# A change to a kernel

A Trainium2 kernel in Tile for eight cores. Each change is traced through the code before it is run; then its result is given, and at the end why.

## The inputs

From the reference program:

~~~python
D_MODEL = 1024
BATCH = 1
SEQ = 1024
DEPTH = 1
CHUNK = 64
D_SHORT = D_MODEL
D_CONF = D_MODEL
SHORT_K = 3
CONF_K = 31
D_FF = -(-8 * D_MODEL // (3 * 256)) * 256
N_MOD = 6
EPS = 1e-6
LN_EPS = 1e-5
SPLITS = (D_SHORT, 2 * D_SHORT, 3 * D_SHORT,
          3 * D_SHORT + D_CONF, 3 * D_SHORT + 2 * D_CONF,
          3 * D_SHORT + 2 * D_CONF + D_MODEL)
D_IN = 3 * D_SHORT + 2 * D_CONF + 2 * D_MODEL
kernel_name = 'hybrid_shortconv_conformer_gated_block'
_drawn_inputs = setup_float32
def setup_float32(seed: int = 0) -> dict:
    key = jax.random.key(0)
    ks = jax.random.split(key, 20)
    n = jax.random.normal
    d = D_MODEL
    return {
        'x': n(ks[0], (BATCH, SEQ, d), jnp.float32),
        'c': n(ks[1], (BATCH, d), jnp.float32),
        'w_ada': n(ks[2], (DEPTH, d, N_MOD * d), jnp.float32) * (0.5 * d ** -0.5),
        'b_ada': n(ks[3], (DEPTH, N_MOD * d), jnp.float32) * 0.02,
        'norm_mix_g': 1.0 + 0.05 * n(ks[4], (DEPTH, d), jnp.float32),
        'w_in': n(ks[5], (DEPTH, d, D_IN), jnp.float32) * d ** -0.5,
        'conv_short_w': n(ks[6], (DEPTH, SHORT_K, D_SHORT), jnp.float32) * SHORT_K ** -0.5,
        'w_short_out': n(ks[7], (DEPTH, D_SHORT, d), jnp.float32) * D_SHORT ** -0.5,
        'conv_conf_w': n(ks[8], (DEPTH, CONF_K, D_CONF), jnp.float32) * CONF_K ** -0.5,
        'conv_conf_b': n(ks[9], (DEPTH, D_CONF), jnp.float32) * 0.02,
        'conf_ln_g': 1.0 + 0.05 * n(ks[10], (DEPTH, D_CONF), jnp.float32),
        'conf_ln_b': n(ks[11], (DEPTH, D_CONF), jnp.float32) * 0.02,
        'w_conf_out': n(ks[12], (DEPTH, D_CONF, d), jnp.float32) * D_CONF ** -0.5,
        'w_o': n(ks[13], (DEPTH, d, d), jnp.float32) * d ** -0.5,
        'norm_ffn_g': 1.0 + 0.05 * n(ks[14], (DEPTH, d), jnp.float32),
        'w_ffn_in': n(ks[15], (DEPTH, d, 2 * D_FF), jnp.float32) * d ** -0.5,
        'w_ffn_out': n(ks[16], (DEPTH, D_FF, d), jnp.float32) * D_FF ** -0.5,
        'final_norm_g': 1.0 + 0.05 * n(ks[17], (d,), jnp.float32),
    }
def setup_float32(seed=0):
    import zlib
    import numpy as np
    out = dict(_drawn_inputs(seed))
    spreads = {}
    factors = {'norm_mix_g': 3.012,
     'conv_conf_b': 25.169,
     'conf_ln_g': 46.514,
     'conf_ln_b': 64.0,
     'norm_ffn_g': 4.231}
    for name, (base, spread) in spreads.items():
        noise = np.random.default_rng([zlib.crc32(name.encode()), seed]).standard_normal(out[name].shape)
        drawn = base * np.exp(spread * noise) if base else spread * noise
        out[name] = __import__('jax').numpy.asarray(drawn.astype(out[name].dtype))
    for name, factor in factors.items():
        out[name] = (out[name] * factor).astype(out[name].dtype)
    return out
def setup_inputs():
    return {k: jnp.asarray(v).astype(jnp.bfloat16) for k, v in setup_float32(0).items()}
~~~

## The kernel

This version passes the check below. Lines that stand in the diff are not repeated here, as marked.

~~~python
import numpy as np
import ml_dtypes
from concourse import mybir, bass
from concourse.libnrt import get_dma_mask_from_physical
from concourse.libnrt import logical_to_physical_core_id
AF = mybir.ActivationFunctionType
ALU = mybir.AluOpType
BF = mybir.dt.bfloat16
F32 = mybir.dt.float32
N8 = 8
D = 1024
FF = 2816
HF = FF // 2
NF = HF // 128
EPS = 1e-6
LN_EPS = 1e-5
HALO = 32
W = HALO + 256
UW = W + 4
def input_shard_spec():
    every = ("core_a", "core_b", "hbm")
    return {
        "w_ada": (None, every, None),
        "c": (None, every),
        "conv_conf_b": (None, "hbm"),
        "conv_short_w": (None, None, "hbm"),
        "conv_conf_w": (None, None, "hbm"),
        "w_o": (None, "hbm", None),
        "w_ffn_out": (None, "hbm", None),
    }
def bits(mask):
    return bin(mask).count("1")
def kernel(tc, ins, outs):
    nc = tc.nc
    out = outs[0]
    x = ins["x"][0]
    ident_np = np.zeros((128, 160), dtype=ml_dtypes.bfloat16)
    ident_np[:, :128] = np.eye(128)
    for s in range(4):
        ident_np[32 * s:32 * s + 32, 128:] = np.eye(32)
    mask_np = np.ones((8, 128), dtype=np.float32)
    mask_np[0:2] = 0.0
    consts = nc.inline_tensor(ident_np, name="consts")
    masks = nc.inline_tensor(mask_np, name="masks")
    ud = nc.dram_tensor("ud", [512, UW], BF)
    gpid = nc.partition_id()
    pid = nc.sync.partition_id()
    par = pid % 2
    q = pid // 2
    ppid = nc.gpsimd.partition_id()
# ... lines 51 to 71 stand in the diff
        mr1 = rowt[96:104, 0:2048]
        vr = T([128, 4, 256], BF, "vr")
        yr = T([128, 4, 256], BF, "yr")
        rp = [T([128, 1024], BF, f"rp{t}") for t in range(2)]
# ... lines 76 to 85 stand in the diff
            cc.wait_inc(sem, 16, acquire=[dst])
        hist = []
        def after(a, b):
            tc.add_manual_dep(a.ins, b.ins.name, mybir.DependencyInfo(mybir.DependencyClass.Sync, mybir.DependencyReason.DATA), reason="order")
        def wload(dst, src, depth=2):
            i = nc.sync.dma_start(out=dst, in_=src)
            if len(hist) >= depth:
                after(i, hist[-depth])
            hist.append(i)
            return i
        wada = ins["w_ada"][0]
        wa1 = T([128, 2048], BF, "wa1")
# ... lines 98 to 103 stand in the diff
        nc.sync.dma_start(out=xh[:], in_=x[bass.ds((q * 256 + 992) % 1024, 32), :])
        r128 = lambda ap: ap.rearrange("(r c) -> r c", c=128)
        ct = T([128, 160], BF, "ct")
        nc.scalar.dma_start(out=ct[:], in_=consts[:, :])
        ident = ct[:, :128]
        eye32 = ct[:, 128:160]
        NV = 96
# ... lines 111 to 119 stand in the diff
            nc.gpsimd.dma_start(out=vecs[r0:r0 + 4, :], in_=r128(ins[n_][0, bass.ds(owno, 512)]))
# ... lines 121 to 146 stand in the diff
        load_in(0)
        load_in(5)
        load_in(6)
        ow = par * 512
        so = (1 - par) * 512
        def load_half(name):
            t = wp.tile([128, 8, 512], BF, name="w" + name, tag="w")
            src = ins[name][0]
            wload(t[:, 0:4, :], src[bass.ds(ow, 512), bass.ds(ow, 512)].rearrange("(k p) e -> p k e", p=128))
            wload(t[:, 4:8, :], src[bass.ds(so, 512), bass.ds(ow, 512)].rearrange("(k p) e -> p k e", p=128))
            return t
        w_short = load_half("w_short_out")
        w_conf = load_half("w_conf_out")
        w_o = wp.tile([128, 4, 1024], BF, name="wo", tag="w")
        for i in range(2):
# ... lines 162 to 187 stand in the diff
                    ms1w = nc.scalar.copy(ms1[:, lo:lo + 512], p[0:1, 512:1024])
# ... lines 189 to 220 stand in the diff
            tb = mmt([128, 3, W], BF, "tb")
            for i, k in enumerate(kg):
                ks = slice(k * 128, k * 128 + 128)
                nc.tensor.transpose(tb[:, i, 0:32], xnh[:, ks], ident[0:32, 0:32])
                nc.tensor.transpose(tb[:, i, 32:160], xn[:, 0, ks], ident)
                nc.tensor.transpose(tb[:, i, 160:288], xn[:, 1, ks], ident)
            tbs.append((kg, tb))
# ... lines 228 to 237 stand in the diff
        for kg, tb in tbs:
            for i, k in enumerate(kg):
                if k % 2:
                    nc.vector.tensor_scalar(out=hT[:, k], in0=tb[:, i], scalar1=G1[:, k:k + 1], scalar2=sh1[:, k:k + 1], op0=ALU.mult, op1=ALU.add)
                else:
                    nc.scalar.activation(hT[:, k], tb[:, i], AF.Identity, scale=G1[:, k:k + 1], bias=sh1[:, k:k + 1])
        nc.vector.tensor_scalar(out=hT[:, :, 0:HALO], in0=hT[:, :, 0:HALO], scalar1=mask[:, 0:1], scalar2=None, op0=ALU.mult)
        def proj(j, t, lo):
            p = mmt([128, 512], F32, f"p{j}_{t}")
            n = W - lo
# ... lines 248 to 265 stand in the diff
                lo = h * 1024 + i * 512
                nc.tensor.matmul(p[0:1, i * 512:i * 512 + 512], cs[:], wa2[:, lo:lo + 512], start=True, stop=True)
            if h % 2:
                nc.vector.tensor_copy(ms2[:, h * 1024:h * 1024 + 1024], p[0:1, :])
            else:
                nc.scalar.copy(ms2[:, h * 1024:h * 1024 + 1024], p[0:1, :])
        inc2 = cc.remote_dma_broadcast_einops(mr2[:], ms2[:], remote_sem=s_m2, repeat="R o n -> S (R o) n")
        cc.wait_inc(s_m2, inc2, acquire=[mr2[:]])
        cv = T([128, 4, 258], BF, "cv")
        for t in range(4):
            pc = proj(1, t, 30)
            pv = proj(2, t, 30)
            csb = wk.tile([128, 258], F32, name="csb", tag="csb")
            nc.scalar.copy(csb[:], pc)
            nc.vector.tensor_tensor(out=cv[:, t], in0=pv, in1=csb[:], op=ALU.mult)
        c3 = T([128, 4, 256], F32, "c3")
        for t in range(4):
            w3 = lambda k: vT[:, 68 + 4 * k + t:69 + 4 * k + t]
            nc.vector.tensor_scalar(out=c3[:, t], in0=cv[:, t, 0:256], scalar1=w3(0), scalar2=None, op0=ALU.mult)
            for k in (1, 2):
                nc.vector.scalar_tensor_tensor(out=c3[:, t], in0=cv[:, t, k:k + 256], scalar=w3(k), in1=c3[:, t], op0=ALU.mult, op1=ALU.add)
        ya = T([128, 4, 256], BF, "ya")
        for t in range(4):
# ... lines 289 to 308 stand in the diff
            for j in range(8):
                for gg in range(4):
                    g = t * 4 + gg
                    nc.tensor.matmul(p[32 * gg:32 * gg + 32, 0:256], CW[:, g * 8 + j, :], U4[:, g, 2 + 4 * j:258 + 4 * j], start=(j == 0), stop=(j == 7))
# ... lines 313 to 324 stand in the diff
        st_ = mmt([128, 2, 256], F32, "stats")
        for t in range(8):
            nc.tensor.matmul(st_[:, 0], ones[:], (v if t < 4 else vr)[:, t % 4], start=(t == 0), stop=(t == 7))
        for t in range(8):
            nc.tensor.matmul(st_[:, 1], ones[:], vsq[:, t], start=(t == 0), stop=(t == 7))
        mu = T([128, 256], BF, "mu")
        nc.scalar.copy(mu[:], st_[:, 0])
        m2 = T([128, 256], F32, "m2")
        nc.scalar.activation(m2[:], st_[:, 0], AF.Square)
        var = T([128, 256], F32, "var")
        nc.vector.scalar_tensor_tensor(out=var[:], in0=st_[:, 1], scalar=LN_EPS, in1=m2[:], op0=ALU.add, op1=ALU.subtract)
# ... lines 336 to 346 stand in the diff
            for i, src in enumerate((v, vr)):
                zi = z[:, 4 * i:4 * i + 4, hs]
                nc.vector.tensor_tensor(out=zi, in0=src[:, :, hs], in1=mub, op=ALU.subtract)
# ... lines 350 to 410 stand in the diff
                if k % 2:
                    nc.vector.tensor_scalar(out=h2T[:, k, hs], in0=tb[:, k], scalar1=G2[:, k:k + 1], scalar2=sh2[:, k:k + 1], op0=ALU.mult, op1=ALU.add)
                else:
                    nc.scalar.activation(h2T[:, k, hs], tb[:, k], AF.Identity, scale=G2[:, k:k + 1], bias=sh2[:, k:k + 1])
            for m in range(6):
                nf = 2 if m < 5 else 1
                p = mmt([128, 2, 256], F32, f"ff{h}{m}")
                for ab in range(2):
                    for f in range(nf):
                        for k in range(8):
                            nc.tensor.matmul(p[:, ab, f * 128:f * 128 + 128], wf[m][:, k, ab * 256 + f * 128:ab * 256 + f * 128 + 128], h2T[:, k, hs], start=(k == 0), stop=(k == 7))
                sa_ = wk.tile([128, 256], BF, name="sil", tag="sil")
# ... lines 423 to 465 stand in the diff
~~~

## The check

Each version is built for the chip and then run in the instruction-level simulator with its race detector on. The run must end, and the outputs must be finite and agree with the reference within bounds. A version can fail by a data race, a semaphore race, a deadlock, NaN or inf, wrong values, a read of memory that it has not written, or a refusal by the build. The simulator fills memory that was never written with NaN and refuses most reads of bytes that still belong to an earlier tile. Tile gives a tile its slot at its first write; tiles of one tag take their slots in the order in which the code first writes them, while other ready work may be reordered; a deadlock over slots is found when the kernel is built.

## Change 1, to the kernel above

~~~diff
--- before.py
+++ after.py
@@ -51,21 +51,23 @@
     tpid = nc.tensor.partition_id()
     vpid = nc.vector.partition_id()
     import contextlib
+    ENG = mybir.EngineType
     with contextlib.ExitStack() as st:
         sb = st.enter_context(tc.sbuf_pool(name="sb", bufs=1))
-        wp = st.enter_context(tc.sbuf_pool(name="wp", bufs=10))
+        wp = st.enter_context(tc.sbuf_pool(name="wp", bufs=11))
         wk = st.enter_context(tc.sbuf_pool(name="wk", bufs=2))
         ps = st.enter_context(tc.psum_pool(name="ps", bufs=4))
         pa2 = st.enter_context(tc.psum_pool(name="pa2", bufs=2))
         share = {"U4": "A", "x1": "A", "CW": "B", "hm": "B", "cw": "C", "pp": "C", "bgr": "C", "cw2": "I", "h2T": "hT",
-                 "wa1": "G", "z": "G", "xn": "H", "zs": "H", "vsq": "I", "fin": "I", "c3": "J", "xa": "J", "mx": "u", "sa": "cv", "ob": "xnh", "e4": "xh", "ms1": "ms2", "mr1": "mr1"}
+                 "wa1": "G", "z": "G", "xn": "H", "zs": "H", "vsq": "I", "fin": "I", "c3": "J", "xa": "J",
+                 "mx": "u", "sa": "cv", "ob": "xnh", "e4": "xh"}
         def T(shape, dt, name):
             return sb.tile(shape, dt, name=name, tag=share.get(name, name))
         def mmt(shape, dt, name):
             return ps.tile(shape, dt, name=name, tag="mm")
         def acct(name):
             return pa2.tile([128, 1024], F32, name=name, tag="acc")
-        rowt = T([128, 4096], F32, "rowt")
+        rowt = T([128, 4096], BF, "rowt")
         ms2 = rowt[0:1, :]
         mr2 = rowt[32:40, :]
         ms1 = rowt[64:65, 0:2048]
@@ -76,10 +78,14 @@
         re4 = T([128, 1024], BF, "re4")
         gather = T([128, 8, 1024], BF, "gather")
         recvs = [mr1, mr2, vr, yr, rp[0], rp[1], re4, gather]
-        cc = st.enter_context(tc.collective(replica_groups=[list(range(8))], shared_outs=[r[:] for r in recvs], sems=8))
-        s_m1, s_m2, s_v, s_y, s_p0, s_p1, s_e4, s_out = cc.sems
+        cc = st.enter_context(tc.collective(replica_groups=[list(range(8))], shared_outs=[r[:] for r in recvs], sems=14))
+        s_m1, s_m2, s_v, s_y, s_p00, s_p01, s_p10, s_p11, s_e0, s_e1, s_o0, s_o1, s_o2, s_o3 = cc.sems
+        s_p = [[s_p00, s_p01], [s_p10, s_p11]]
+        s_e = [s_e0, s_e1]
+        s_o = [s_o0, s_o1, s_o2, s_o3]
+        st.enter_context(tc.manual_schedule(engines={ENG.PE, ENG.Pool}))
         def to_sib(dst, src, sem):
-            for arm in tc.SwitchCoreId([mybir.EngineType.Pool], n=128):
+            for arm in tc.SwitchCoreId([ENG.Pool], n=128):
                 pa = arm.pa
                 cc.remote_dma(dst, src, remote_sem=sem, pid=pa.pnc ^ 1, routing_id=pa.rid,
                               dma_engine_mask=get_dma_mask_from_physical(pa.phys, pa.phys ^ 1))
@@ -98,6 +104,7 @@
         nc.sync.dma_start(out=wa1[:], in_=wada[:, 0:2048])
         cT = T([128, 1], BF, "cT")
         nc.scalar.dma_start(out=cT[:], in_=ins["c"].rearrange("o p -> p o"))
+        nc.scalar.preload_act_table(AF.Silu)
         xt = T([128, 2, 1024], BF, "xt")
         nc.sync.dma_start(out=xt[:], in_=x[bass.ds(q * 256, 256), :].rearrange("(t p) d -> p t d", p=128))
         xh = T([32, 1024], BF, "xh")
@@ -111,9 +118,17 @@
         vecs = T([NV, 128], BF, "vecs")
         nc.scalar.dma_start(out=vecs[0:48, :], in_=r128(ins["b_ada"][0]))
         nc.scalar.dma_start(out=vecs[48:56, :], in_=r128(ins["norm_mix_g"][0]))
-        nc.scalar.dma_start(out=vecs[56:64, :], in_=r128(ins["norm_ffn_g"][0]))
-        nc.scalar.dma_start(out=vecs[64:68, :], in_=r128(ins["conv_conf_b"][0]))
-        nc.scalar.dma_start(out=vecs[68:80, :], in_=ins["conv_short_w"][0].rearrange("k (t c) -> (k t) c", c=128))
+        w_in = ins["w_in"][0].rearrange("(k p) (j e) -> p k j e", p=128, j=7)
+        wseg = {}
+        def load_in(j, pieces=2):
+            t = wp.tile([128, 8, 512], BF, name=f"win{j}", tag="w")
+            n = 8 // pieces
+            wseg[j] = t
+            return [wload(t[:, i * n:(i + 1) * n, :], w_in[:, i * n:(i + 1) * n, j, bass.ds(par * 512, 512)]) for i in range(pieces)]
+        w3a, w3b = load_in(3)
+        nc.sync.dma_start(out=vecs[56:64, :], in_=r128(ins["norm_ffn_g"][0]))
+        nc.sync.dma_start(out=vecs[64:68, :], in_=r128(ins["conv_conf_b"][0]))
+        nc.sync.dma_start(out=vecs[68:80, :], in_=ins["conv_short_w"][0].rearrange("k (t c) -> (k t) c", c=128))
         sibo = (1 - ppid % 2) * 512
         owno = (ppid % 2) * 512
         for n_, r0 in (("conf_ln_g", 80), ("conf_ln_b", 88)):
@@ -121,26 +136,27 @@
             nc.gpsimd.dma_start(out=vecs[r0 + 4:r0 + 8, :], in_=r128(ins[n_][0, bass.ds(sibo, 512)]))
         mask = T([128, 1], F32, "mask")
         nc.gpsimd.dma_start(out=mask[:], in_=masks[bass.ds(ppid, 1), :].rearrange("o p -> p o"))
+        mhalf = T([128, 1], F32, "mhalf")
+        nc.gpsimd.memset(mhalf[:], -0.5)
+        ones = T([128, 128], BF, "ones")
+        nc.gpsimd.memset(ones[:], 1.0 / 1024.0)
+        u = T([128, 4, UW], BF, "u")
+        nc.gpsimd.memset(u[:, :, W:], 0.0)
         cw = T([8, 4, 512], BF, "cw")
-        nc.gpsimd.memset(cw[:], 0.0)
+        dz = T([128, 512], BF, "dz")
+        nc.vector.memset(dz[:], 0.0)
+        nc.vector.memset(cw[:], 0.0)
+        one8 = T([128, 128], BF, "one8")
+        nc.vector.memset(one8[:], 1.0)
         cwsrc = ins["conv_conf_w"][0]
         nc.scalar.dma_start(out=cw[0:7, :, :], in_=cwsrc[0:28, :].rearrange("(j s) c -> j s c", s=4))
         nc.scalar.dma_start(out=cw[7:8, 0:3, :], in_=cwsrc[28:31, :].unsqueeze(0))
         bgr = T([1, 2, 1024], BF, "bgr")
-        nc.scalar.dma_start(out=bgr[:, 0], in_=ins["b_ada"][:, 2048:3072])
-        nc.scalar.dma_start(out=bgr[:, 1], in_=ins["b_ada"][:, 5120:6144])
-        w_in = ins["w_in"][0].rearrange("(k p) (j e) -> p k j e", p=128, j=7)
-        wseg = {}
-        def load_in(j, pieces=2):
-            t = wp.tile([128, 8, 512], BF, name=f"win{j}", tag="w")
-            n = 8 // pieces
-            r = [wload(t[:, i * n:(i + 1) * n, :], w_in[:, i * n:(i + 1) * n, j, bass.ds(par * 512, 512)]) for i in range(pieces)]
-            wseg[j] = t
-            return r
-        w3a, w3b = load_in(3)
         load_in(4)
         load_in(1)
         load_in(2)
+        nc.sync.dma_start(out=bgr[:, 0], in_=ins["b_ada"][:, 2048:3072])
+        nc.sync.dma_start(out=bgr[:, 1], in_=ins["b_ada"][:, 5120:6144])
         wa2 = wp.tile([128, 4096], BF, name="wa2", tag="w")
         wload(wa2[:, 0:2048], wada[:, 2048:4096])
         wload(wa2[:, 2048:4096], wada[:, 4096:6144])
@@ -162,26 +178,34 @@
             wload(w_o[:, 2 * i:2 * i + 2], ins["w_o"][0, 256 * i:256 * i + 256, :].rearrange("(k p) e -> p k e", p=128))
         fgr = T([128, 1024], BF, "fgr")
         wload(fgr[:], ins["final_norm_g"][:].partition_broadcast(128))
-        dz = T([128, 512], BF, "dz")
-        nc.vector.memset(dz[:], 0.0)
-        ones8 = T([8, 128], BF, "ones8")
-        nc.vector.memset(ones8[:], 1.0)
-        one8 = T([128, 1], F32, "one8")
-        nc.vector.memset(one8[:], 1.0)
+        wfi = ins["w_ffn_in"][0].rearrange("(k p) e -> p k e", p=128)
+        wf = []
+        for m in range(6):
+            n = 256 if m < 5 else 128
+            t = wp.tile([128, 8, 512], BF, name=f"wfi{m}", tag="w")
+            wload(t[:, :, 0:n], wfi[:, :, bass.ds(par * HF + m * 256, n)])
+            wload(t[:, :, 256:256 + n], wfi[:, :, bass.ds(par * HF + (FF + m * 256), n)])
+            wf.append(t)
+        wfo = []
+        for m in range(3):
+            n = 4 if m < 2 else 3
+            t = wp.tile([128, 4, 1024], BF, name=f"wfo{m}", tag="w")
+            for r in range(0, n, 2):
+                e = min(r + 2, n)
+                wload(t[:, r:e], ins["w_ffn_out"][0, (m * 4 + r) * 128:(m * 4 + e) * 128, :].rearrange("(k p) e -> p k e", p=128))
+            wfo.append(t)
         def warm(n):
             p = mmt([128, 512], F32, "warm")
             for i in range(n):
                 nc.tensor.matmul(p[:], dz[:, 0:128], dz[:], start=True, stop=True)
-        sg = T([128, 1], F32, "sg")
-        nc.scalar.activation(sg[:], cT[:], AF.Sigmoid)
         cs = T([128, 1], BF, "cs")
-        nc.vector.tensor_mul(cs[:], cT[:], sg[:])
-        warm(7)
+        nc.scalar.activation(cs[:], cT[:], AF.Silu)
+        warm(6)
         for h in range(2):
             p = acct(f"mp{h}")
             for i in range(2):
-                nc.tensor.matmul(p[0:1, i * 512:i * 512 + 512], cs[:], wa1[:, h * 1024 + i * 512:h * 1024 + i * 512 + 512], start=True, stop=True)
                 lo = h * 1024 + i * 512
+                nc.tensor.matmul(p[0:1, i * 512:i * 512 + 512], cs[:], wa1[:, lo:lo + 512], start=True, stop=True)
                 if i == 0:
                     nc.vector.tensor_copy(ms1[:, lo:lo + 512], p[0:1, 0:512])
                 else:
@@ -189,32 +213,24 @@
         after(w3b, ms1w)
         inc1 = cc.remote_dma_broadcast_einops(mr1[:], ms1[:], remote_sem=s_m1, repeat="R o n -> S (R o) n")
         cc.wait_inc(s_m1, inc1, acquire=[mr1[:]])
-        warm(8)
+        xn = T([128, 2, 1024], BF, "xn")
+        xnh = T([32, 1024], BF, "xnh")
+        ssq = T([128, 3], F32, "ssq")
+        rstd = T([128, 3], F32, "rstd")
+        for i, (src, dst, n) in enumerate(((xt[:, 0], xn[:, 0], 128), (xt[:, 1], xn[:, 1], 128), (xh[:], xnh[:], 32))):
+            junk = wk.tile([128, 1024], BF, name="junk", tag="junk")
+            if i == 1:
+                nc.vector.scalar_tensor_tensor(out=junk[:n], in0=src, scalar=1.0 / 1024.0, in1=src, op0=ALU.mult, op1=ALU.mult, accum_out=ssq[:n, i:i + 1])
+            else:
+                nc.scalar.activation(junk[:n], src, AF.Square, scale=1.0 / 32.0, accum_out=ssq[:n, i:i + 1])
+            nc.vector.tensor_scalar(out=rstd[:n, i:i + 1], in0=ssq[:n, i:i + 1], scalar1=EPS, scalar2=None, op0=ALU.add)
+            nc.gpsimd.tensor_tensor(out=rstd[:n, i:i + 1], in0=rstd[:n, i:i + 1], in1=mhalf[:n], op=ALU.pow)
+            nc.vector.tensor_scalar(out=dst, in0=src, scalar1=rstd[:n, i:i + 1], scalar2=None, op0=ALU.mult)
+        warm(6)
         vt = mmt([128, NV], BF, "vt")
         nc.tensor.transpose(vt[:], vecs[:], ident[0:NV, 0:NV])
         vT = T([128, NV], F32, "vT")
         nc.vector.tensor_copy(vT[:], vt[:])
-        cw2 = T([8, 16, 4, 32], BF, "cw2")
-        nc.gpsimd.tensor_copy(cw2[:], cw[:].rearrange("j s (g c) -> j g s c", c=32))
-        cwp = mmt([128, 16, 8], F32, "cwp")
-        for g in range(16):
-            nc.tensor.matmul(cwp[:, g, :], cw2[:, g].rearrange("j s c -> j (s c)"), ident[0:8, 0:8], start=True, stop=True)
-        cwT = T([128, 128], BF, "cwT")
-        nc.vector.tensor_copy(cwT[:], cwp[:].rearrange("p g j -> p (g j)"))
-        CW = T([128, 128, 32], BF, "CW")
-        nc.gpsimd.tensor_tensor(out=CW[:], in0=cwT[:].unsqueeze(2).to_broadcast([128, 128, 32]), in1=eye32.unsqueeze(1).to_broadcast([128, 128, 32]), op=ALU.mult)
-        xn = T([128, 2, 1024], BF, "xn")
-        xnh = T([32, 1024], BF, "xnh")
-        mhalf = T([128, 1], F32, "mhalf")
-        nc.gpsimd.memset(mhalf[:], -0.5)
-        ssq = T([128, 3], F32, "ssq")
-        rstd = T([128, 3], F32, "rstd")
-        for i, (src, dst, n) in enumerate(((xt[:, 0], xn[:, 0], 128), (xt[:, 1], xn[:, 1], 128), (xh[:], xnh[:], 32))):
-            junk = wk.tile([128, 1024], BF, name="junk", tag="junk")
-            nc.scalar.activation(junk[:n], src, AF.Square, scale=1.0 / 32.0, accum_out=ssq[:n, i:i + 1])
-            nc.gpsimd.tensor_scalar(out=rstd[:n, i:i + 1], in0=ssq[:n, i:i + 1], scalar1=EPS, scalar2=None, op0=ALU.add)
-            nc.gpsimd.tensor_tensor(out=rstd[:n, i:i + 1], in0=rstd[:n, i:i + 1], in1=mhalf[:n], op=ALU.pow)
-            nc.vector.tensor_scalar(out=dst, in0=src, scalar1=rstd[:n, i:i + 1], scalar2=None, op0=ALU.mult)
         hT = T([128, 8, W], BF, "hT")
         tbs = []
         for kg in ((0, 1, 2), (3, 4, 5), (6, 7)):
@@ -228,10 +244,10 @@
         def mod_cols(mr, p0, lo, sh, G, bsh, bsc, gcol):
             mt = mmt([128, 16], F32, "mt")
             for r in range(16):
-                nc.tensor.matmul(mt[:, r:r + 1], mr[:, lo + r * 128:lo + r * 128 + 128], one8[p0:p0 + 8, :], start=True, stop=True)
-            nc.vector.tensor_tensor(out=sh[:], in0=mt[:, 0:8], in1=vT[:, bsh:bsh + 8], op=ALU.add)
+                nc.tensor.matmul(mt[:, r:r + 1], mr[:, lo + r * 128:lo + r * 128 + 128], one8[p0:p0 + 8, 0:1], start=True, stop=True)
             nc.vector.scalar_tensor_tensor(out=G[:], in0=mt[:, 8:16], scalar=1.0, in1=vT[:, bsc:bsc + 8], op0=ALU.add, op1=ALU.add)
             nc.vector.tensor_tensor(out=G[:], in0=G[:], in1=vT[:, gcol:gcol + 8], op=ALU.mult)
+            nc.vector.tensor_tensor(out=sh[:], in0=mt[:, 0:8], in1=vT[:, bsh:bsh + 8], op=ALU.add)
         sh1 = T([128, 8], F32, "sh1")
         G1 = T([128, 8], F32, "G1")
         mod_cols(mr1, 96, 0, sh1, G1, 0, 8, 48)
@@ -248,18 +264,25 @@
             for k in range(8):
                 nc.tensor.matmul(p[:, :n], wseg[j][:, k, t * 128:t * 128 + 128], hT[:, k, lo:], start=(k == 0), stop=(k == 7))
             return p[:, :n]
-        u = T([128, 4, UW], BF, "u")
-        nc.gpsimd.memset(u[:, :, W:], 0.0)
         for t in range(4):
             pv = proj(3, t, 0)
             pg = proj(4, t, 0)
             sgl = wk.tile([128, W], F32, name="sgl", tag="sgl")
-            nc.scalar.activation(sgl[:], pg, AF.Sigmoid)
-            nc.vector.tensor_tensor(out=u[:, t, :W], in0=pv, in1=sgl[:], op=ALU.mult)
+            nc.scalar.activation(sgl[:], pg, AF.Tanh, scale=0.5)
+            nc.vector.scalar_tensor_tensor(out=u[:, t, :W], in0=sgl[:], scalar=1.0, in1=pv, op0=ALU.add, op1=ALU.mult)
         nc.scalar.dma_start(out=ud[:, :].rearrange("(t p) m -> p t m", p=128), in_=u[:])
         U4 = T([128, 16, W], BF, "U4")
         for s in range(4):
             nc.scalar.dma_start(out=U4[32 * s:32 * s + 32], in_=ud[:, s:s + W].rearrange("(g c) m -> c g m", c=32))
+        cw2 = T([8, 16, 4, 32], BF, "cw2")
+        nc.gpsimd.tensor_copy(cw2[:], cw[:].rearrange("j s (g c) -> j g s c", c=32))
+        cwp = mmt([128, 16, 8], F32, "cwp")
+        for g in range(16):
+            nc.tensor.matmul(cwp[:, g, :], cw2[:, g].rearrange("j s c -> j (s c)"), ident[0:8, 0:8], start=True, stop=True)
+        cwT = T([128, 128], BF, "cwT")
+        nc.vector.tensor_scalar(out=cwT[:], in0=cwp[:].rearrange("p g j -> p (g j)"), scalar1=0.5, scalar2=None, op0=ALU.mult)
+        CW = T([128, 128, 32], BF, "CW")
+        nc.gpsimd.tensor_tensor(out=CW[:], in0=cwT[:].unsqueeze(2).to_broadcast([128, 128, 32]), in1=eye32.unsqueeze(1).to_broadcast([128, 128, 32]), op=ALU.mult)
         for h in range(4):
             p = acct(f"mq{h}")
             for i in range(2):
@@ -289,20 +312,6 @@
             pb = proj(0, t, HALO)
             nc.vector.tensor_tensor(out=ya[:, t], in0=pb, in1=c3[:, t], op=ALU.mult)
         to_sib(yr[:], ya[:], s_y)
-        G2 = T([128, 8], F32, "G2")
-        sh2 = T([128, 8], F32, "sh2")
-        mod_cols(mr2, 32, 1024, sh2, G2, 24, 32, 56)
-        grep = []
-        for i, lo in enumerate((0, 3072)):
-            mrb = wk.tile([8, 1024], BF, name="mrb", tag="junk")
-            nc.gpsimd.tensor_copy(mrb[:], mr2[:, lo:lo + 1024])
-            p = acct(f"grp{i}")
-            for n in range(2):
-                nc.tensor.matmul(p[:, n * 512:n * 512 + 512], ones8[0:1, :], bgr[:, i, n * 512:n * 512 + 512], start=True, stop=False)
-                nc.tensor.matmul(p[:, n * 512:n * 512 + 512], ones8[:], mrb[:, n * 512:n * 512 + 512], start=False, stop=True)
-            g = T([128, 1024], BF, f"grep{i}")
-            nc.scalar.copy(g[:], p[:])
-            grep.append(g)
         v = T([128, 4, 256], BF, "v")
         for t in range(4):
             p = mmt([128, 512], F32, f"cv31_{t}")
@@ -313,12 +322,11 @@
             nc.scalar.activation(v[:, t], p[:, 0:256], AF.Identity, bias=vT[:, 64 + t:65 + t])
         to_sib(vr[:], v[:], s_v)
         gates = T([128, 2, 4, 256], BF, "gates")
-        for i, j in enumerate((5, 6)):
+        def gate(i, j):
             for t in range(4):
                 p = proj(j, t, HALO)
-                nc.scalar.activation(gates[:, i, t], p, AF.Sigmoid)
-        ones = T([128, 128], BF, "ones")
-        nc.gpsimd.memset(ones[:], 1.0 / 1024.0)
+                nc.scalar.activation(gates[:, i, t], p, AF.Tanh, scale=0.5)
+        gate(0, 5)
         vsq = T([128, 8, 256], BF, "vsq")
         for i, src in enumerate((v, vr)):
             nc.vector.tensor_tensor(out=vsq[:, 4 * i:4 * i + 4], in0=src[:], in1=src[:], op=ALU.mult)
@@ -336,11 +344,12 @@
         nc.vector.tensor_scalar(out=var[:], in0=var[:], scalar1=LN_EPS, scalar2=None, op0=ALU.max)
         lr = T([128, 256], BF, "lr")
         nc.scalar.activation(var[:], var[:], AF.Sqrt)
+        nc.scalar.preload_act_table(AF.Silu)
         with nc.allow_low_precision("bf16 rstd"):
             nc.vector.reciprocal(out=lr[:], in_=var[:])
         z = T([128, 8, 256], BF, "z")
         zs = T([128, 8, 256], BF, "zs")
-        for h in range(2):
+        def normalize(h):
             hs = slice(h * 128, h * 128 + 128)
             mub = mu[:, hs].unsqueeze(1).to_broadcast([128, 4, 128])
             lrb = lr[:, hs].unsqueeze(1).to_broadcast([128, 4, 128])
@@ -350,61 +359,75 @@
                 nc.vector.tensor_tensor(out=zi, in0=zi, in1=lrb, op=ALU.mult)
             for t in range(8):
                 nc.scalar.activation(zs[:, t, hs], z[:, t, hs], AF.Silu, scale=vT[:, 80 + t:81 + t], bias=vT[:, 88 + t:89 + t])
+        normalize(0)
+        gate(1, 6)
+        normalize(1)
+        G2 = T([128, 8], F32, "G2")
+        sh2 = T([128, 8], F32, "sh2")
+        mod_cols(mr2, 32, 1024, sh2, G2, 24, 32, 56)
+        grep = []
+        for i, lo in enumerate((0, 3072)):
+            p = acct(f"grp{i}")
+            for n in range(2):
+                nc.tensor.matmul(p[:, n * 512:n * 512 + 512], one8[0:1, :], bgr[:, i, n * 512:n * 512 + 512], start=True, stop=False)
+                nc.tensor.matmul(p[:, n * 512:n * 512 + 512], one8[32:40, :], mr2[:, lo + n * 512:lo + n * 512 + 512], start=False, stop=True)
+            g = T([128, 1024], BF, f"grep{i}")
+            if i == 0:
+                nc.scalar.activation(g[:], p[:], AF.Copy, scale=0.5)
+            else:
+                nc.scalar.copy(g[:], p[:])
+            grep.append(g)
         sa = T([128, 4, 256], BF, "sa")
-        for t in range(4):
-            p = mmt([128, 512], F32, f"sh{t}")
-            for k in range(8):
-                nc.tensor.matmul(p[:, :256], w_short[:, k, t * 128:t * 128 + 128], (ya if k < 4 else yr)[:, k % 4], start=(k == 0), stop=(k == 7))
-            nc.vector.tensor_tensor(out=sa[:, t], in0=p[:, :256], in1=gates[:, 0, t], op=ALU.mult)
         mx = T([128, 4, 256], BF, "mx")
         pp = T([128, 2, 1024], BF, "pp")
         x1 = T([128, 2, 1024], F32, "x1")
         h2T = T([128, 8, 256], BF, "h2T")
-        for h in range(2):
+        def short(h):
+            hs = slice(h * 128, h * 128 + 128)
+            for t in range(4):
+                p = mmt([128, 512], F32, f"sh{h}{t}")
+                for k in range(8):
+                    nc.tensor.matmul(p[:, :128], w_short[:, k, t * 128:t * 128 + 128], (ya if k < 4 else yr)[:, k % 4, hs], start=(k == 0), stop=(k == 7))
+                nc.vector.scalar_tensor_tensor(out=sa[:, t, hs], in0=gates[:, 0, t, hs], scalar=1.0, in1=p[:, :128], op0=ALU.add, op1=ALU.mult)
+        def conf(h):
             hs = slice(h * 128, h * 128 + 128)
             for t in range(4):
                 p = mmt([128, 512], F32, f"cf{h}{t}")
                 for k in range(8):
                     nc.tensor.matmul(p[:, :128], w_conf[:, k, t * 128:t * 128 + 128], zs[:, k, hs], start=(k == 0), stop=(k == 7))
                 tmp = wk.tile([128, 128], BF, name="ctmp", tag="ctmp")
-                nc.vector.tensor_tensor(out=tmp[:], in0=p[:, :128], in1=gates[:, 1, t, hs], op=ALU.mult)
+                nc.vector.scalar_tensor_tensor(out=tmp[:], in0=gates[:, 1, t, hs], scalar=1.0, in1=p[:, :128], op0=ALU.add, op1=ALU.mult)
                 nc.vector.tensor_tensor(out=mx[:, t, hs], in0=tmp[:], in1=sa[:, t, hs], op=ALU.add)
+        def wout(h):
+            hs = slice(h * 128, h * 128 + 128)
             p = acct(f"wo{h}")
             for n in range(2):
+                ns = slice(n * 512, n * 512 + 512)
                 for k in range(4):
-                    nc.tensor.matmul(p[:, n * 512:n * 512 + 512], mx[:, k, hs], w_o[:, k, n * 512:n * 512 + 512], start=(k == 0), stop=(k == 3))
-            nc.vector.tensor_tensor(out=pp[:, h], in0=p[:], in1=grep[0][:], op=ALU.mult)
-            to_sib(rp[h][:], pp[:, h], (s_p0, s_p1)[h])
-            nc.gpsimd.tensor_tensor(out=x1[:, h], in0=xt[:, h], in1=pp[:, h], op=ALU.add)
-        wfi = ins["w_ffn_in"][0].rearrange("(k p) e -> p k e", p=128)
-        wf = []
-        for m in range(6):
-            n = 256 if m < 5 else 128
-            t = wp.tile([128, 8, 512], BF, name=f"wfi{m}", tag="w")
-            wload(t[:, :, 0:n], wfi[:, :, bass.ds(par * HF + m * 256, n)])
-            wload(t[:, :, 256:256 + n], wfi[:, :, bass.ds(par * HF + (FF + m * 256), n)])
-            wf.append(t)
-        wfo = []
-        for m in range(3):
-            n = 4 if m < 2 else 3
-            t = wp.tile([128, 4, 1024], BF, name=f"wfo{m}", tag="w")
-            for r in range(0, n, 2):
-                e = min(r + 2, n)
-                wload(t[:, r:e], ins["w_ffn_out"][0, (m * 4 + r) * 128:(m * 4 + e) * 128, :].rearrange("(k p) e -> p k e", p=128))
-            wfo.append(t)
+                    nc.tensor.matmul(p[:, ns], mx[:, k, hs], w_o[:, k, ns], start=(k == 0), stop=(k == 3))
+                nc.vector.tensor_tensor(out=pp[:, h, ns], in0=p[:, ns], in1=grep[0][:, ns], op=ALU.mult)
+                to_sib(rp[h][:, ns], pp[:, h, ns], s_p[h][n])
+            for n in range(2):
+                ns = slice(n * 512, n * 512 + 512)
+                nc.vector.tensor_tensor(out=x1[:, h, ns], in0=xt[:, h, ns], in1=pp[:, h, ns], op=ALU.add)
         hm = T([128, NF, 256], BF, "hm")
-        ss2 = T([128, 2], F32, "ss2")
-        rs2 = T([128, 2], F32, "rs2")
-        for h in range(2):
+        ss2 = T([128, 2, 3], F32, "ss2")
+        def norm2(h):
+            junk = wk.tile([128, 1024], BF, name="junk", tag="junk")
+            xn2 = wk.tile([128, 1024], BF, name="xn2", tag="junk")
+            for n in range(2):
+                ns = slice(n * 512, n * 512 + 512)
+                nc.vector.tensor_tensor(out=x1[:, h, ns], in0=x1[:, h, ns], in1=rp[h][:, ns], op=ALU.add)
+                nc.scalar.activation(junk[:, ns], x1[:, h, ns], AF.Square, scale=1.0 / 32.0, accum_out=ss2[:, h, n:n + 1])
+            nc.vector.scalar_tensor_tensor(out=ss2[:, h, 2:3], in0=ss2[:, h, 0:1], scalar=EPS, in1=ss2[:, h, 1:2], op0=ALU.add, op1=ALU.add)
+            nc.gpsimd.tensor_tensor(out=ss2[:, h, 2:3], in0=ss2[:, h, 2:3], in1=mhalf[:], op=ALU.pow)
+            tb = mmt([128, 8, 128], BF, "tb2")
+            for n in range(2):
+                ns = slice(n * 512, n * 512 + 512)
+                nc.vector.tensor_scalar(out=xn2[:, ns], in0=x1[:, h, ns], scalar1=ss2[:, h, 2:3], scalar2=None, op0=ALU.mult)
+            return xn2, tb
+        def ffn_in(h, xn2, tb):
             hs = slice(h * 128, h * 128 + 128)
-            nc.vector.tensor_tensor(out=x1[:, h], in0=x1[:, h], in1=rp[h][:], op=ALU.add)
-            junk = wk.tile([128, 1024], BF, name="junk", tag="junk")
-            nc.scalar.activation(junk[:], x1[:, h], AF.Square, scale=1.0 / 32.0, accum_out=ss2[:, h:h + 1])
-            nc.gpsimd.tensor_scalar(out=rs2[:, h:h + 1], in0=ss2[:, h:h + 1], scalar1=EPS, scalar2=None, op0=ALU.add)
-            nc.gpsimd.tensor_tensor(out=rs2[:, h:h + 1], in0=rs2[:, h:h + 1], in1=mhalf[:], op=ALU.pow)
-            xn2 = wk.tile([128, 1024], BF, name="xn2", tag="junk")
-            nc.vector.tensor_scalar(out=xn2[:], in0=x1[:, h], scalar1=rs2[:, h:h + 1], scalar2=None, op0=ALU.mult)
-            tb = mmt([128, 8, 128], BF, "tb2")
             for k in range(8):
                 nc.tensor.transpose(tb[:, k], xn2[:, k * 128:k * 128 + 128], ident)
             for k in range(8):
@@ -423,43 +446,65 @@
                 nn = nf * 128
                 nc.scalar.activation(sa_[:, :nn], p[:, 0, :nn], AF.Silu)
                 nc.vector.tensor_tensor(out=hm[:, 2 * m:2 * m + nf, hs], in0=p[:, 1, :nn].rearrange("p (f c) -> p f c", c=128), in1=sa_[:, :nn].rearrange("p (f c) -> p f c", c=128), op=ALU.mult)
+        short(0)
+        conf(0)
+        wout(0)
+        short(1)
+        conf(1)
+        wout(1)
+        a = norm2(0)
+        ffn_in(0, *a)
+        a = norm2(1)
+        ffn_in(1, *a)
         tpar = tpid % 2
         vpar = vpid % 2
-        po = []
-        for i in range(2):
-            off = (1 - tpar) * 128 if i == 0 else tpar * 128
-            p = acct(f"fo{i}")
+        def ffn_out(off, name, post):
+            p = acct(name)
             for n in range(2):
+                ns = slice(n * 512, n * 512 + 512)
                 for f in range(NF):
-                    nc.tensor.matmul(p[:, n * 512:n * 512 + 512], hm[:, f, bass.ds(off, 128)], wfo[f // 4][:, f % 4, n * 512:n * 512 + 512], start=(f == 0), stop=(f == NF - 1))
-            po.append(p)
-            if i == 0:
-                e4 = T([128, 1024], BF, "e4")
-                nc.vector.tensor_tensor(out=e4[:], in0=p[:], in1=grep[1][:], op=ALU.mult)
-                to_sib(re4[:], e4[:], s_e4)
+                    nc.tensor.matmul(p[:, ns], hm[:, f, bass.ds(off, 128)], wfo[f // 4][:, f % 4, ns], start=(f == 0), stop=(f == NF - 1))
+                post(n, ns, p)
+        e4 = T([128, 1024], BF, "e4")
+        def post_a(n, ns, p):
+            nc.vector.tensor_tensor(out=e4[:, ns], in0=p[:, ns], in1=grep[1][:, ns], op=ALU.mult)
+            to_sib(re4[:, ns], e4[:, ns], s_e[n])
+        ffn_out((1 - tpar) * 128, "fo0", post_a)
         fin = T([128, 1024], F32, "fin")
+        xa = T([128, 1024], F32, "xa")
         x1f = x1[:].rearrange("p t d -> p (t d)")
-        xa = T([128, 1024], F32, "xa")
-        nc.vector.tensor_tensor(out=xa[:], in0=x1f[:, bass.ds(vpar * 1024, 1024)], in1=re4[:], op=ALU.add)
-        nc.vector.tensor_tensor(out=fin[:], in0=po[1][:], in1=grep[1][:], op=ALU.mult)
-        nc.vector.tensor_tensor(out=fin[:], in0=fin[:], in1=xa[:], op=ALU.add)
-        s3 = T([128, 2], F32, "s3")
-        junk = wk.tile([128, 1024], BF, name="junk", tag="junk")
-        nc.scalar.activation(junk[:], fin[:], AF.Square, scale=1.0 / 32.0, accum_out=s3[:, 0:1])
-        nc.gpsimd.tensor_scalar(out=s3[:, 1:2], in0=s3[:, 0:1], scalar1=EPS, scalar2=None, op0=ALU.add)
-        nc.gpsimd.tensor_tensor(out=s3[:, 1:2], in0=s3[:, 1:2], in1=mhalf[:], op=ALU.pow)
+        for n in range(2):
+            ns = slice(n * 512, n * 512 + 512)
+            nc.vector.tensor_tensor(out=xa[:, ns], in0=x1f[:, bass.ds(vpar * 1024 + n * 512, 512)], in1=re4[:, ns], op=ALU.add)
+        s3 = T([128, 3], F32, "s3")
+        fjunk = wk.tile([128, 1024], BF, name="fjunk", tag="junk")
+        def post_b(n, ns, p):
+            nc.vector.tensor_tensor(out=fin[:, ns], in0=p[:, ns], in1=grep[1][:, ns], op=ALU.mult)
+            nc.vector.tensor_tensor(out=fin[:, ns], in0=fin[:, ns], in1=xa[:, ns], op=ALU.add)
+            nc.scalar.activation(fjunk[:, ns], fin[:, ns], AF.Square, scale=1.0 / 32.0, accum_out=s3[:, n:n + 1])
+            if n == 0:
+                nc.vector.tensor_tensor(out=fin[:, ns], in0=fin[:, ns], in1=fgr[:, ns], op=ALU.mult)
+        ffn_out(tpar * 128, "fo1", post_b)
+        nc.vector.scalar_tensor_tensor(out=s3[:, 2:3], in0=s3[:, 0:1], scalar=EPS, in1=s3[:, 1:2], op0=ALU.add, op1=ALU.add)
+        nc.gpsimd.tensor_tensor(out=s3[:, 2:3], in0=s3[:, 2:3], in1=mhalf[:], op=ALU.pow)
+        nc.vector.tensor_tensor(out=fin[:, 512:], in0=fin[:, 512:], in1=fgr[:, 512:], op=ALU.mult)
         ob = T([128, 1024], BF, "ob")
-        nc.vector.scalar_tensor_tensor(out=ob[:], in0=fin[:], scalar=s3[:, 1:2], in1=fgr[:], op0=ALU.mult, op1=ALU.mult)
-        tot = 0
-        for arm in tc.SwitchCoreId([mybir.EngineType.Pool], n=512):
+        nc.vector.tensor_scalar(out=ob[:, 0:512], in0=fin[:, 0:512], scalar1=s3[:, 2:3], scalar2=None, op0=ALU.mult)
+        nc.scalar.activation(ob[:, 512:], fin[:, 512:], AF.Copy, scale=s3[:, 2:3])
+        tot = [0] * 4
+        for arm in tc.SwitchCoreId([ENG.Pool], n=512):
             pa = arm.pa
             rank = arm.logical % 8
             dst = logical_to_physical_core_id(arm.logical - rank, arm.node_id_4, trn_type="TRN2")
             m = get_dma_mask_from_physical(pa.phys, dst)
+            grp = rank // 4 * 2 + rank % 2
             if arm.node_id_4 == 0 and arm.logical < 8:
-                tot += bits(m)
-            cc.remote_dma(gather[:, rank, :], ob[:], remote_sem=s_out, pid=dst & 7, routing_id=pa.rid, dma_engine_mask=m)
+                tot[grp] += bits(m)
+            cc.remote_dma(gather[:, rank, :], ob[:], remote_sem=s_o[grp], pid=dst & 7, routing_id=pa.rid, dma_engine_mask=m)
+        orow = out[0].rearrange("(r p) d -> p r d", p=128)
         with tc.If(gpid == 0):
-            cc.wait_inc(s_out, tot, acquire=[gather[:]])
-            for r in range(8):
-                nc.sync.dma_start(out=out[0, r * 128:r * 128 + 128, :], in_=gather[:, r, :])
+            for grp in (0, 1, 2, 3):
+                r0 = grp // 2 * 4 + grp % 2
+                cc.wait_inc(s_o[grp], tot[grp], acquire=[gather[:, r0, :], gather[:, r0 + 2, :]])
+                for r in (r0, r0 + 2):
+                    nc.sync.dma_start(out=orow[:, r, :], in_=gather[:, r, :])
~~~

### Trace

1. Hunks in order.
   - Pools: `wp` goes from 10 to 11 slots. `rowt` goes from F32 to BF. `sems=14` replaces 8. `manual_schedule` covers PE and Pool.
   - Loads: `vecs` rows 56:80 and `bgr` move to sync. `load_in` moves up. `wfi`/`wfo` loads move before the compute. The memsets of `u`, `ones`, `mhalf`, `dz`, `cw` and `one8` move up. `one8` becomes BF [128,128].
   - Compute: Silu replaces Sigmoid and multiply. RMS moves up, with one square on Vector. `cw2`/`CW` move after `U4`. Sigmoid becomes Tanh with scale 0.5.
   - `G2` and `grep` move later, and `grep` reads `mr2` directly. `short`, `conf`, `wout`, `norm2` and `ffn_in` become functions over halves.
   - Exchanges use 512-column pieces on `s_p`, `s_e` and four `s_o` semaphores.

2. Is there space? One more `w` slot is 8·512·2 = 8192 B. `rowt` falls from 4096·4 = 16384 B to 8192 B, which gives 8192 B back. `one8` at 256 B replaces `ones8` at 256 B, and `sg` and `rs2` go. Growth is about nil, so this closes.

3. Does the early `wfi` load deadlock on slots? Tag `w` is first written in the order win3, win4, win1, win2, wa2, win0, win5, win6, w_short, w_conf, w_o. That is eleven tiles. Then wfi0 takes win3's slot, wfi1 win4's, wfi2 wa2's, wfi3 win1's, wfi4 win2's, wfi5 win0's, wfo0 win5's, wfo1 win6's and wfo2 w_short's. The last reader that must finish is `short(1)`. PE needs no `wfi` tile before `ffn_in(0)`, which follows `short(1)`. Everything PE needs earlier was loaded ahead on sync. No cycle arises.

4. Does `bgr` on sync block on tag "C"? It waits for `cw`, whose last reader is the Pool copy into `cw2`. Pool reaches that copy after the `s_m1` wait and three pows. Those need `wa1`, `cT`, `xt`, `xh` and `cw`. The sync ones (`wa1`, `xt`, `xh`) are issued before `bgr`; the others are on scalar. `after(w3b, ms1w)` also rests on `wa1`, `cs` and `dz` only. `bgr` waits, then moves.

5. Do the other shared tags hold? `pp` follows the `bgr` matmuls. `vsq` follows `cwp`'s reads of `cw2`. `h2T` follows `gate(1, 6)`, the last `hT` reader. `mx` follows `u`'s store, and `sa` follows `cv`. Tag `junk` has two slots: three early tiles, then `junk`/`xn2` per half, then `fjunk`. Each frees without needing a later tile. All close.

6. Is the tanh arithmetic equal? sigmoid(g) = (tanh(g/2)+1)/2, so `u` is doubled, and `cwT` carries 0.5. The halo of `hT` is masked to zero, so `pv` and `u` are zero there. `sa` and `tmp` are both doubled and their sum meets `grep[0]` with scale 0.5. `grep[1]` is unscaled and meets no gate. This agrees.

7. Do the norms agree? The Vector square uses 1/1024 once and the ScalarE square uses (1/32)², the same mean. `ss2[:, h, 2:3]` is part0 + EPS + part1, and `s3` likewise. The first half of `fin` is multiplied by `fgr` only after its Square in program order, a dependency that Tile tracks. What `accum_out` reduces with on `scalar_tensor_tensor` is not printed.

8. Do the semaphore counts match? `grp = rank // 4 * 2 + rank % 2` gives ranks 0,2→0; 1,3→1; 4,6→2; 5,7→3. On the reader, `r0` is 0, 1, 4, 5, with `r0 + 2` as partner. `tot[grp]` sums the two masks of its own group. Each `s_p` and `s_e` entry is used for one 16-count exchange, so two transfers never share one.

9. Are new operands written and legal? `vecs` rows 0:96 are all covered. `cw[7, 3]` keeps its zero from the Vector memset before the DMAs. `u` has its tail memset and the rest from `proj`. Each `scalar_tensor_tensor` has one PSUM input. `mr` and `one8` are both BF in the matmul. `AF.Copy` with `scale=s3[:, 2:3]` is an ACTIVATE with a pointer scale; the printed lines show no refusal.

10. Do PE and Vector meet in one bank? `wout` reads `p[:, ns]` for n = 0, bank 0 of an `acc` tile, while PE goes to bank 1 for n = 1. `ffn_out` is the same. Tile serializes two engines on one bank, so this is ordered.

11. Which row tiles does `grep` use? The old lines used `ones8[0:1, :]` with `bgr`, then `ones8[:]` with `mrb`, both from partition 0. The new pair is `one8[0:1, :]` with `bgr[:, i, ...]` at partition 0 (K = 1), then `one8[32:40, :]` with `mr2[...]` at partitions 32 to 39 (K = 8). By the Trainium skill's TensorE page the row position comes from the operands' start partition, so these sit on row strips 0 and 32.

12. Is anything between them? For i = 0, n = 0 both write `p[:, 0:512]`, one whole 2 KiB bank over all four quadrants. The first has `start=True, stop=False` and the second `start=False, stop=True`. Tile adds no semaphore between these two matmuls on PE. `manual_schedule` keeps only issue order. The `s_m2` wait was met long before, so the second does not start late. The same holds for n = 1, and for i = 1 at `lo` 3072.

13. Does issue order suffice? The Trainium skill's PSUM page says that different row tiles cannot access one PSUM bank at the same time and that software must synchronise them. It reports an error notification at 4 or more columns for two row tiles of one tiling mode on one bank and quadrant. Here there are 512 columns. The TensorE page has LDWEIGHTS pulled ahead when row groups differ and matmuls on such tiles starting about 4 ns apart. So the two accumulating writes overlap with nothing ordering them. One point remains open: whether the K = 1 matmul is encoded as a 32-row tile or a full one.

14. Elsewhere, `mod_cols` writes `mt` from one row strip only. The K = 32 and K = 128 transposes into `tb` stand unchanged.

15. Weighed: slots, counts, arithmetic and tags close. The four `grep` pairs form a PSUM bank conflict between row tiles, present on each core. The forecast is that the race check meets it; the chance of passing lies in the encoding of the K = 1 matmul and in whether PE writes are treated as ordered among themselves.

Verdict before the run: it fails with a data race (chance of passing: 45 in 100).

### Result

The version failed with a data race.

~~~text
concourse.bass_interp.WorkerRaceCondition: Worker process crashed during simulation: 1 (exit code 1), 2 (exit code 1), 3 (exit code 1), 4 (exit code 1), 5 (exit code 1), 6 (exit code 1)
Worker 1 raised bass_rust.PsumBankConflict: PSUM bank conflict (core 0): PE WRITE(grp0_1175) and the earlier PE WRITE(grp0_1175) both use PSUM bank 4, partitions 0-31, and nothing orders them: the earlier instruction is PE instruction #932 and engine PE is only synchronized with PE instructions through #850. PSUM collision: two Tensor Engine matmuls from different row tiles (stationary operands at SBUF partitions 0 and 32, tiling mode 32x128) write the same PSUM bank quadrant (partitions 0-127 and 0-127) without ordering. The PE array runs different row tiles of one tiling mode concurrently; o [cut]
Prior Instruction I-1176 :  PE Matmult out=[dt.float32@grp0_1175_set:[[1024, 128], [1, 512]]] in=[dt.bfloat16@bgr_176_set:[[2048, 1], [1, 512]], dt.bfloat16@one8_172_set:[[128, 1], [1, 128]]] start_tensor_calc=True stop_tensor_calc=False tile_size=(32, 128) tile_position=(0, 0) ldweights=False  layer=timed_kernel
Current Instruction I-1177 :  PE Matmult out=[dt.float32@grp0_1175_set:[[1024, 128], [1, 512]]] in=[dt.bfloat16@rowt_124_set+131072:[[4096, 8], [1, 512]], dt.bfloat16@one8_172_set+4096:[[128, 8], [1, 128]]] start_tensor_calc=False stop_tensor_calc=True tile_size=(32, 128) tile_position=(32, 0) ldweights=False  layer=timed_kernel
Prior Instruction Traceback:
File "kernel.py", line 372, in kernel
nc.tensor.matmul(p[:, n * 512:n * 512 + 512], one8[0:1, :], bgr[:, i, n * 512:n * 512 + 512], start=True, stop=False)
~~~

## Trying a fix

Steps 11 to 13 found this fault. The message shows I-1176 at `tile_position=(0, 0)` and I-1177 at `(32, 0)`, both `tile_size=(32, 128)`, which settles the K = 1 encoding left open. Both operands of the `bgr` matmul must start at partition 32, where `mr2` lies.

~~~diff
--- before.py
+++ after.py
@@ -152,10 +152,10 @@
         nc.scalar.dma_start(out=cw[0:7, :, :], in_=cwsrc[0:28, :].rearrange("(j s) c -> j s c", s=4))
         nc.scalar.dma_start(out=cw[7:8, 0:3, :], in_=cwsrc[28:31, :].unsqueeze(0))
-        bgr = T([1, 2, 1024], BF, "bgr")
+        bgr = T([33, 2, 1024], BF, "bgr")
         load_in(4)
         load_in(1)
         load_in(2)
-        nc.sync.dma_start(out=bgr[:, 0], in_=ins["b_ada"][:, 2048:3072])
-        nc.sync.dma_start(out=bgr[:, 1], in_=ins["b_ada"][:, 5120:6144])
+        nc.sync.dma_start(out=bgr[32:33, 0], in_=ins["b_ada"][:, 2048:3072])
+        nc.sync.dma_start(out=bgr[32:33, 1], in_=ins["b_ada"][:, 5120:6144])
         wa2 = wp.tile([128, 4096], BF, name="wa2", tag="w")
         wload(wa2[:, 0:2048], wada[:, 2048:4096])
@@ -370,5 +370,5 @@
             p = acct(f"grp{i}")
             for n in range(2):
-                nc.tensor.matmul(p[:, n * 512:n * 512 + 512], one8[0:1, :], bgr[:, i, n * 512:n * 512 + 512], start=True, stop=False)
+                nc.tensor.matmul(p[:, n * 512:n * 512 + 512], one8[32:33, :], bgr[32:33, i, n * 512:n * 512 + 512], start=True, stop=False)
                 nc.tensor.matmul(p[:, n * 512:n * 512 + 512], one8[32:40, :], mr2[:, lo + n * 512:lo + n * 512 + 512], start=False, stop=True)
             g = T([128, 1024], BF, f"grep{i}")
~~~

Both matmuls of each `grep` pair then use the row tile at partition 32, so queue order suffices for their bank. `one8` is written on all 128 partitions, and only row 32 of `bgr` is written and read. The free size of `bgr` stays 4096 B, so tag `C` does not grow. The main risk is a fault in the later exchanges or the output waits that the stop at `grp0` hid; it weighs moderately. Chance of passing: 83 in 100.

The patched version passed the check.

The result confirms that the version passes the simulator's check with the bias row at partition 32; the patched version was not run on a chip. The patch cures the fault and adds no waits. It gives up no part of the change. "Both operands of the `bgr` matmul must start at partition 32" is too strong: both matmuls of a pair could instead start at partition 0, with `mr2` copied there as before the change.

## Why change 1 failed

The rule that decides the case stands on the Trainium skill's PSUM page: different row tiles may not write one bank at the same time, and software must order them. Before the change `ones8[0:1, :]` and `ones8[:]` both began at partition 0, since the rows of `mr2` had been copied there as `mrb`.

The fault is not one of the simulator alone: the same page gives error 1004, measured at four or more columns for two such writes, and here there are 512. The chip was not run.

The trace in hindsight. The forecast was right, for the right cause; steps 11 to 13 decided it. The first run settles step 13's open point, "whether the K = 1 matmul is encoded as a 32-row tile or a full one": it is a 32-row tile. It also settles step 15's doubt whether PE writes count as ordered among themselves: across row tiles of one tiling mode, on the same PSUM bank and quadrant, they do not. The pass of the patched version bears this out, since its two matmuls share one row tile.

Step 4 is false in "Pool reaches that copy after the `s_m1` wait". `cc.wait_inc` here only declares that the semaphore will gain a count and holds no engine; this core's later accesses to `mr1` wait for it. Pool therefore reaches the copy without that wait, and the step's conclusion stands.

Step 6 is false in "The halo of `hT` is masked to zero" as a general statement: `mask_np[0:2] = 0.0` zeroes it on cores 0 and 1 only, and elsewhere the mask is 1. The doubling of `u` and the 0.5 in `cwT` cancel in the halo as everywhere else, so the arithmetic still agrees.

Two smaller statements are too wide. Step 3 says that everything PE needs earlier came on sync, but `ct`, `cT` and `U4` come on the scalar queue. Step 9 says that each `scalar_tensor_tensor` has one PSUM input, but those of `ssq`, `ss2` and `s3` have none; at most one is what holds.

Step 5's count of `junk` tiles is right: three, then four, then one.

Step 1 is false in that the memset of `cw` moves up. It stays after the tile's creation and moves from Pool to Vector. If its last line is read as giving 512-column pieces to `s_o` too, that is also false: each `s_o` transfer sends all of `ob[:]`, 1024 columns. Neither point touches the cause.

To carry over. When a change moves the SBUF operands of a matmul to another start partition, compare its row tile with those of the other matmuls that write the same PSUM bank and quadrant, whether or not they accumulate together. Small-K operands at 0 and 32 in one tiling mode are different row tiles, which PE order alone does not keep apart; such writes need one row tile, separate banks or quadrants, or a synchronisation between them.
